# Sequence model with pooling, attention, mixed retention and stick-breaking heads, gated FFNs

A Trainium2 kernel in raw Bass, and a series of changes to it. Each change is traced through the code, then its result is given.

The kernel runs a pooling block, an attention block and two mixing layers, each followed by a gated FFN, as one sequence of numbered weight tiles. SP loads the main weight units into two `RAW` buffers. ACT copies each tile to `WH[made % 3]` and raises `hi`, and GpSimd (tiles below `BYDVE`) or DVE writes the rounding remainder to `WL`. PE multiplies both parts and raises `mm`, while ACT and DVE, reading its results out of rotating PSUM banks, and GpSimd, working in SBUF, do norms, activations and residuals. Later phases reuse the SBUF bytes of earlier ones, and hand-written semaphore waits order the engines; `Queue.wait_ge` drops a wait that the same engine has already met.

## The inputs

The reference program's inputs, by name, type and shape:

~~~text
x: float32 [1, 512, 1024]
c: float32 [1, 1024]
ada_w: float32 [2, 1024, 6144]
ada_b: float32 [2, 6144]
norm1_g: float32 [2, 1024]
norm2_g: float32 [2, 1024]
pool_w_in: float32 [1, 1024, 1024]
pool_w_grp: float32 [1, 4, 256, 256]
pool_scale: float32 [1, 1024]
pool_w_out: float32 [1, 1024, 1024]
kv_norm_g: float32 [1024]
kv_ada_w: float32 [1024, 2048]
kv_ada_b: float32 [2048]
w_kv: float32 [1024, 6144]
attn_w_q: float32 [1, 1024, 3072]
attn_w_o: float32 [1, 1024, 1024]
ffn_w_up: float32 [2, 1024, 5632]
ffn_conv_w: float32 [2, 3, 2816]
ffn_conv_b: float32 [2, 2816]
ffn_w_down: float32 [2, 2816, 1024]
final_g: float32 [1024]
norm1_g_2: float32 [2, 1024]
w_in_2: float32 [2, 1024, 3584]
ret_norm_g_2: float32 [2, 512]
sb_norm_g_2: float32 [2, 512]
w_out_2: float32 [2, 1024, 1024]
norm2_g_2: float32 [2, 1024]
w_gate_2: float32 [2, 1024, 2816]
w_up_2: float32 [2, 1024, 2816]
w_down_2: float32 [2, 2816, 1024]
final_g_2: float32 [1024]
~~~

## The kernel

This version passes the check below. Parts that the changes do not touch are left out, as marked.

~~~python
import math
import numpy as np
import concourse.bass as bass
from concourse import mybir
F32 = mybir.dt.float32
F32R = mybir.dt.float32r
ALU = mybir.AluOpType
ACT = mybir.ActivationFunctionType
AX_X = mybir.AxisListType.X
D, S, F, KC, FC, HC = 1024, 512, 2816, 8, 22, 11
NEG = -1.0e30
EPS = 1e-6
SLOT = 2048
WSLOT = HC * 128
GRP = 5
PAIR_TILES = [("w_kv", 0, "k"), ("attn_w_q", 0, "q"), ("w_kv", 1, "k"), ("attn_w_q", 1, "q"), ("w_kv", 2, "k"),
              ("attn_w_q", 2, "q"), ("w_kv", 0, "v"), ("w_kv", 1, "v"), ("w_kv", 2, "v")]
HEADS = [(kind, x) for x in range(4) for kind in "sr"]
HEAD_TILES = {"r": (("k", 4), ("q", 0), ("v", 8), ("g", 12)), "s": (("k", 20), ("q", 16), ("v", 24))}
def plan():
    def ada(name, layer, first, blocks):
        return [("ada", first + i, [(name, layer, 0, KC, b, 1) for b in blocks[i:i + 2]])
                for i in range(0, len(blocks), 2)]
    def pairs(tiles):
        return [("main", None, tiles[i:i + 2]) for i in range(0, len(tiles), 2)]
# ... lines 26 to 32 left out
    def square(name, layer, blocks):
        return [(name, layer, 0, KC, n, 1) for n in blocks]
    def ffn(gate, up, down, layer):
        out = []
        for half in range(2):
            for j in range(half * HC, half * HC + HC):
                out.append(("main", None, [(gate[0], layer, 0, KC, gate[1] + j, 1),
                                           (up[0], layer, 0, KC, up[1] + j, 1)]))
            out += [("main", None, [(down, layer, half * HC, HC, n, 1)]) for n in range(8)]
        return out
# ... lines 43 to 71 left out
def words(tile):
    return tile[3] * tile[5] * 128
COLS = [("ada_b", 96), ("kv_ada_b", 16), ("norm1_g", 16), ("norm2_g", 16), ("pool_scale", 8),
        ("kv_norm_g", 8), ("final_g", 8), ("norm1_g_2", 16), ("norm2_g_2", 16), ("final_g_2", 8),
        ("ret_norm_g_2", 8), ("sb_norm_g_2", 8), ("ffn_conv_w", 132), ("ffn_conv_b", 44)]
COL = {}
NCOL = 0
# ... lines 79 to 82 left out
    def pow2(m):
        start = 2.0 ** (-(2.0 ** -(math.log2(m) - 3)))
        return [start ** (i + 1) for i in range(m)]
# ... lines 86 to 114 left out
UNITS = plan()
USIZE = [sum(words(t) for t in u[2]) for u in UNITS]
UOFF = [0]
for _s in USIZE:
    UOFF.append(UOFF[-1] + 128 * _s)
TILES = [(u, j) for u, unit in enumerate(UNITS) if unit[0] == "main" for j in range(len(unit[2]))]
NTILE = len(TILES)
PLACE = [sum(1 for v in UNITS[:u] if v[0] == UNITS[u][0]) for u in range(len(UNITS))]
POOL0, FFN0, ATT0, WO0, FFN1, IN0, OUT0, FFN2, IN1, OUT1, FFN3 = (0, 17, 77, 149, 157, 217, 245, 253, 313, 341, 349)
BYDVE = 79
RES = {"pool": 0, FFN0: 8, WO0: 24, FFN1: 32, OUT0: 48, FFN2: 56, OUT1: 72, FFN3: 80}
POOLED = (3, 4, 5, 6, 7, 0, 1, 2)
GROUPS = (2, 3, 0, 1)
def mm_at(t):
    return t + 1 + (3 if t >= 7 else 0) + (3 if t >= 8 else 0)
def banks():
    every, n, of = (0, 1, 2, 3, 4, 5, 6), 0, {}
    def take(key, among=every):
        nonlocal n
        n += 1
        of[key] = among[n % len(among)]
# ... lines 136 to 155 left out
    take("norm3")
    for t in range(FFN1, IN0):
        take(t)
    for first, out, ffn, end in ((IN0, OUT0, FFN2, IN1), (IN1, OUT1, FFN3, NTILE)):
        for t in range(first, out):
            take(t, (0, 1))
# ... lines 162 to 169 left out
BANK = banks()
SL = slopes()
class Queue:
    def __init__(self, engine):
        self.engine, self.met = engine, {}
    def wait_ge(self, sem, value):
        if value > self.met.get(id(sem), 0):
            self.engine.wait_ge(sem, value)
            self.met[id(sem)] = value
class Core:
    def __init__(self, nc, stream, cd, colsd, xt, basd, attd, retd, out):
# ... lines 181 to 183 left out
        def at(name, offset, n, dt=F32):
            return nc.alloc_sbuf_tensor_at(name, [128, n], dt, offset=offset)
# ... lines 186 to 194 left out
        self.PS = [nc.alloc_psum_tensor(f"PS{i}", [128, 512], F32) for i in range(8)]
        self.AR = [at("AR0", 109632, SLOT), at("AR1", 117824, SLOT), at("AR2", 126016, SLOT)]
        self.COND = at("COND", 134208, 1024)
        early = {"SQ": [at(f"SQ{i}a", 138304 + 2048 * i, 512) for i in range(2)], "R": at("Ra", 142400, 512),
                 "T": [at(f"T{i}a", 144448 + 2048 * i, 512) for i in range(3)],
                 "V": [at(f"V{i}a", 150592 + 2048 * i, 512) for i in range(4)]}
        self.PH, self.PL = at("H2Ha", 158784, 4096, F32R), at("H2La", 175168, 4096, F32R)
        self.PU = [at(f"U{i}", 191552 + 2112 * i, 528) for i in range(2)]
        self.PV = [[at(f"V{j}{i}", 195776 + 4224 * i + 2112 * j, 528) for j in range(2)] for i in range(2)]
        self.AH, self.AL = at("H2Hb", 109632, 4096, F32R), at("H2Lb", 126016, 4096, F32R)
        self.ATT = at("ATT", 142400, 1152)
        self.QT = [at(f"QT{i}", 147008 + 6144 * i, 1536) for i in range(2)]
        self.KT = [at(f"KT{i}", 159296 + 6144 * i, 1536) for i in range(2)]
        self.VV = [at(f"VV{i}", 171584 + 6144 * i, 1536) for i in range(2)]
        self.OT, self.VF, self.STAT = at("OT", 183872, 4096), at("VF", 200256, 512), at("STAT", 202304, 16)
        self.AT = [at(f"T{i}b", 208512 + 2048 * i, 512) for i in range(3)]
        self.AV = [at(f"V{i}b", 214656 + 2048 * i, 512) for i in range(4)]
        self.SB = [at("SB0", 202368, 1536), at("SB1", 208512, 1536)]
        self.PT = [at("PT0", 214656, 1536), at("PT1", 220800, 1536)]
        late = {"SQ": [at(f"SQ{i}q", 109632 + 2048 * i, 512) for i in range(2)], "R": at("Rc", 113728, 512),
                "T": [at(f"T{i}c", 115776 + 2048 * i, 512) for i in range(3)],
                "V": [at(f"V{i}c", 121920 + 2048 * i, 512) for i in range(4)]}
        self.NORM = [early] * 3 + [late] * 6
        self.GH = [at("GHa", 158784, 5632, F32R), at("GHb", 130112, 5632, F32R)]
        self.GL = [at("GLa", 181312, 5632, F32R), at("GLb", 152640, 5632, F32R)]
        self.Y = [[at(f"Ya{i}", 203840 + 2048 * i, 512) for i in range(2)],
                  [at(f"Yb{i}", 175168 + 2048 * i, 512) for i in range(2)]]
        self.SI = [[at(f"SIa{i}", 207936 + 2048 * i, 512) for i in range(2)],
                   [at(f"SIb{i}", 179264 + 2048 * i, 512) for i in range(2)]]
        gh, gl = at("GHd", 113728, 5632, F32R), at("GLd", 136256, 5632, F32R)
        si = [at(f"SId{i}", 162880 + 2048 * i, 512) for i in range(2)]
        self.GH += [gh, gh]
        self.GL += [gl, gl]
        self.SI += [si, si]
        self.HH, self.HL = at("H2Hc", 113728, 4096, F32R), at("H2Lc", 130112, 4096, F32R)
        self.RT = at("RT", 146496, 3072)
        self.Q = [at(f"Q{i}", 158784 + 2048 * i, 512) for i in range(3)]
        self.K = [at(f"K{i}", 164928 + 2048 * i, 512) for i in range(3)]
        self.G = [at(f"G{i}", 171072 + 2048 * i, 512) for i in range(2)]
        self.W = [at(f"W{i}", 175168 + 2048 * i, 512) for i in range(3)]
        self.VR = at("VR", 181312, 512)
        self.TMP = {"k": at("TMP0", 183360, 512), "q": at("TMP1", 185408, 512)}
        self.AA, self.SPL = at("AA", 187456, 1280), at("SPL", 192576, 1280)
        self.SPH, self.SPO = at("SPH", 197696, 1280, F32R), at("SPO", 202816, 1280, F32R)
        self.KR = at("KR", 207936, 256, F32R)
        self.OB = [at(f"OB{i}", 208960 + 2048 * i, 512) for i in range(2)]
        self.OC = [at(f"OC{i}", 213056 + 2048 * i, 512) for i in range(2)]
        self.ONES = self.ONE128[:, :]
        self.IDENT, self.STRICT, self.MEANS = self.BAS[:, 0:128], self.BAS[:, 384:512], self.BAS[:, 512:576]
        self.ONE, self.EPSC = self.KON[:, 0:1], self.KON[:, 1:2]
        self.UNEGR, self.NONESR = self.KR[:, 0:128], self.KR[:, 128:256]
        self.COS, self.SIN = self.RT[:, 2048:2560], self.RT[:, 2560:3072]
        def sem(name):
            return nc.alloc_semaphore(name)
        self.raw, self.ara = [sem(f"raw{i}") for i in range(2)], [sem(f"ara{i}") for i in range(3)]
        self.d_c, self.d_co, self.d_bas, self.d_att, self.d_ret = (
            sem(n) for n in ("d_c", "d_co", "d_bas", "d_att", "d_ret"))
        self.d_x, self.d_out = [sem(f"d_x{i}") for i in range(2)], sem("d_out")
        self.kon, self.cond, self.ada, self.gain = sem("kon"), sem("cond"), sem("ada"), sem("gain")
        self.hi, self.lop, self.lod, self.mm = sem("hi"), sem("lop"), sem("lod"), sem("mm")
        self.sq, self.ssum, self.nmm, self.nln, self.nrs = (sem(n) for n in ("sq", "ssum", "nmm", "nln", "nrs"))
        self.sq2, self.ssum2, self.nmm2 = sem("sq2"), sem("ssum2"), sem("nmm2")
        self.nt, self.nv, self.nh, self.nld, self.nlp = (sem(n) for n in ("nt", "nv", "nh", "nld", "nlp"))
        self.res, self.xh, self.xl = sem("res"), sem("xh"), sem("xl")
        self.vstep, self.sstep, self.pstep = sem("vstep"), sem("sstep"), sem("pstep")
        self.pz, self.pu, self.p3, self.ph, self.pl, self.goh, self.gol = (
            sem(n) for n in ("pz", "pu", "p3", "ph", "pl", "goh", "gol"))
        self.ya, self.yc, self.sa, self.si, self.sp, self.gm, self.gh, self.gl = (
            sem(n) for n in ("ya", "yc", "sa", "si", "sp", "gm", "gh", "gl"))
        self.at, self.av1, self.ah1, self.ah0, self.av0, self.al0, self.al1 = (
            sem(n) for n in ("at", "av1", "ah1", "ah0", "av0", "al0", "al1"))
        self.qk, self.vf, self.vt, self.vv, self.s0, self.s1, self.b0, self.b4, self.ex, self.nd = (
            sem(n) for n in ("qk", "vf", "vt", "vv", "s0", "s1", "b0", "b4", "ex", "nd"))
        self.tr, self.pta, self.ptd, self.pv, self.ot, self.oh, self.olp, self.old = (
            sem(n) for n in ("tr", "pta", "ptd", "pv", "ot", "oh", "olp", "old"))
        self.t0, self.t1, self.t2, self.fac, self.xs = (sem(n) for n in ("t0", "t1", "t2", "fac", "xs"))
        self.kr, self.turn, self.tmp1, self.tmp2, self.rot, self.sinp, self.rq = (
            sem(n) for n in ("kr", "turn", "tmp1", "tmp2", "rot", "sinp", "rq"))
        self.sexp, self.mx, self.sqk, self.g0, self.vr, self.vrt, self.w = (sem(n) for n in ("sexp", "mx", "sqk", "g0", "vr", "vrt", "w"))
        self.zr, self.rd, self.ro, self.oo_r, self.rm, self.rc, self.rsq, self.gs = (
            sem(n) for n in ("zr", "rd", "ro", "oo_r", "rm", "rc", "rsq", "gs"))
# ... lines 276 to 282 left out
    def xk(self, k):
        return chunk(self.XT, k)
    def cols(self, name, i, n=1):
        return self.CO[:, COL[name] + i:COL[name] + i + n]
    def mod(self, first, n=8):
        return self.MOD[:, first:first + n]
    def low(self, t):
        return (self.lop, t + 1) if t < BYDVE else (self.lod, t + 1 - BYDVE)
    def squared(self, v, k):
        if k == 0:
            return self.SS
        return self.NORM[v]["SQ"][1 if k == 7 or (v != 4 and k % 2 == 0) else 0]
def chunk(buf, k):
    return buf[:, 512 * k:512 * k + 512]
def plain(ap):
    return ap
def permuted(ap):
    return ap.rearrange("p (r j) -> p j r", r=4)
def natural(ap):
    return ap.rearrange("p (j r) -> p j r", r=4)
OFF, WID = (0, 512, 896, 1152), (512, 384, 256, 128)
SBK = ((2, 0), (3, 0), (4, 0), (3, 384))
LBK = ((5, 0), (6, 0), (7, 0), (6, 384))
def pe_program(c):
    nc, q = c.nc, Queue(c.nc.tensor)
    PS = c.PS
    free = {}
    def vacate(b):
        if b in free:
            q.wait_ge(*free[b])
    def mm(out, weights, moving, start, stop):
        return nc.tensor.matmul(out, weights, moving, start=start, stop=stop, skip_group_check=True)
# ... lines 315 to 349 left out
    def turn4(b, blocks, sem):
        for n, block in enumerate(blocks):
            ins = nc.tensor.transpose(PS[b][:, 128 * n:128 * n + 128], block, c.IDENT)
        ins.then_inc(sem, 1)
# ... lines 354 to 361 left out
    def normed(a):
        return lambda k: (c.nlp, 4 * a + k // 2 + 1) if k % 2 else (c.nld, 4 * a + k // 2 + 1)
    def split(first):
        return lambda k: (c.xl, first + k + 1)
# ... lines 366 to 396 left out
    def ffn(f, t0, ready, scaled, mid=None):
        def freed(j, up):
            if up:
                return (c.gm, 22 * f + j + 1)
            return (c.yc, 22 * f + j + 1) if f < 2 else (c.sa, 22 * (f - 2) + j + 1)
        if scaled:
            group(t0, [(c.H1H, c.H1L, ready)] * 3, [freed(0, False), freed(0, True), freed(1, False)])
        for half in range(2):
            for jj in range(HC):
                j = half * HC + jj
                for up in range(2):
                    t = t0 + 30 * half + 2 * jj + up
                    if scaled and t < t0 + 3:
                        continue
                    gemm(t, c.H1H, c.H1L, ready, freed(j, up), mid if t == t0 else None)
            for n in range(8):
                gemm(t0 + 30 * half + 22 + n, c.GH[f], c.GL[f], lambda k: (c.gl, 22 * f + HC * half + k + 1),
                     (c.res, RES[t0] + 8 * half + n + 1))
    norm(1, BANK["norm1"])
    ffn(0, FFN0, normed(1), True)
    norm(2, BANK["norm2"])
    hq, hkv = (lambda k: (c.al0, k + 1)), (lambda k: (c.al1, k + 1))
    group(ATT0, [(c.AH, c.AL, hkv), (c.H1H, c.H1L, hq), (c.AH, c.AL, hkv)], [(c.qk, x + 1) for x in range(3)])
    def turn_v(p, g):
        q.wait_ge(c.vf, 3 * p + g + 1)
        vacate(5)
        q.wait_ge(c.d_bas, 16)
        turn4(5, [c.VF[:, 128 * n:128 * n + 128] for n in range(4)], c.vt)
        free[5] = (c.vv, 3 * p + g + 1)
    def scores(p, r):
        i, u = p % 2, 4 * p + r
        QT, KT = c.QT[i], c.KT[i]
        q.wait_ge(c.qk, 6 * p + 6)
        for hh in range(2):
            po = slice(64 * hh, 64 * hh + 64)
            vacate(2 + hh)
            mm(PS[2 + hh][:, :], QT[po, 128 * r:128 * r + 128], KT[po, 0:512], True, True).then_inc(c.s0, 1)
            if hh == 0:
                vacate(4)
            else:
                q.wait_ge(c.s1, 2 * u + 1)
            for g in (1, 2):
                o = 512 * g + 128 * r
                ins = mm(PS[4][:, 256 * hh + 128 * g - 128:256 * hh + 128 * g], QT[po, o:o + 128], KT[po, o:o + 128],
                         hh == 0 and g == 1, True)
            ins.then_inc(c.s1, 1)
            free[2 + hh] = (c.b0, 2 * u + hh + 1)
        free[4] = (c.b4, u + 1)
    def turn_p(p, r, x):
        u = 4 * p + r
        b = 6 + (3 * u + x) % 2 if p < 7 else (7, 2, 3)[x]
        q.wait_ge(c.nd, 2 * u + 2)
        vacate(b)
        turn4(b, [c.SB[u % 2][:, 512 * x + 128 * n:512 * x + 128 * n + 128] for n in range(4)], c.tr)
        free[b] = (c.ptd, u + 1) if x == 1 else (c.pta, 2 * u + (x == 2) + 1)
    def values(p, r):
        u = 4 * p + r
        VV, PT = c.VV[p % 2], c.PT[u % 2]
        q.wait_ge(c.pta, 2 * u + 2)
        q.wait_ge(c.ptd, u + 1)
        q.wait_ge(c.vv, 3 * p + 3)
        vacate(5)
        for x in range(6):
            g, kt = (0, x) if x < 4 else (x - 3, r)
            for hh in range(2):
                o = 512 * g + 128 * kt + 64 * hh
                ins = mm(PS[5][64 * hh:64 * hh + 64, 0:128], VV[:, o:o + 64],
                         PT[:, 768 * hh + 128 * x:768 * hh + 128 * x + 128], x == 0, x == 5)
        ins.then_inc(c.pv, 1)
        free[5] = (c.ot, u + 1)
    for t in range(72):
        p, x = divmod(t, 9)
        if p and x in (0, 2, 4, 7):
            for third in range(2):
                turn_p(p - 1, {0: 0, 2: 1, 4: 2, 7: 3}[x], third)
# ... lines 472 to 506 left out
    def ho(k):
        return (c.old if k % 2 else c.olp, k // 2 + 1)
# ... lines 509 to 525 left out
    def r2(l, x):
# ... lines 527 to 529 left out
        for y in range(4):
            q.wait_ge(c.rd, 4 * h + y + 1)
            ins = mm(PS[5][:, 128 * y:512], c.W[n % 3][:, 128 * y:128 * y + 128], c.AA[:, OFF[y]:OFF[y] + WID[y]],
                     y == 0, y == 3)
        ins.then_inc(c.ro, 1)
        free[5] = (c.oo_r, h + 1)
    def r3(l, x):
        h = 4 * l + x
        q.wait_ge(c.oo_r, h + 1)
        vacate(6)
        mm(PS[6][:, :], c.ONES, c.OB[1][:, :], True, True).then_inc(c.rm, 1)
        free[6] = (c.rc, h + 1)
    def s1(l, x):
        h, n = 4 * l + x, 2 * x % 3
        q.wait_ge(c.sqk, 2 * h + 2)
        products(l, x, c.K[n], c.Q[n], c.zs)
        for y in (0, 1, 2, 3):
            free[SBK[y][0]] = (c.zf, 4 * h + y + 1)
    def s2(l, x):
        h = 4 * l + x
        q.wait_ge(c.kr, l + 1)
        for y in (3, 2, 1, 0):
            b, c0 = LBK[y]
            vacate(b)
            for j in range(y, 4):
                q.wait_ge(c.spo, 4 * h + j + 1)
                out, key = PS[b][:, c0 + 128 * (j - y):c0 + WID[y]], c.UNEGR if j == y else c.NONESR
                mm(out, key, c.SPH[:, OFF[j]:OFF[j] + WID[j]], j == y and y != 1, j == 3)
                ins = mm(out, key, c.SPO[:, OFF[j]:OFF[j] + WID[j]], False, j == 3)
            ins.then_inc(c.lat, 1)
        for y in (3, 2, 1, 0):
            free[LBK[y][0]] = (c.laf, 4 * h + 4 - y)
    def s3(l, x):
# ... lines 563 to 565 left out
        for y in range(4):
            q.wait_ge(c.wst, 4 * h + 4 - y)
            ins = mm(PS[2][:, 128 * y:512], c.W[n % 3][:, 128 * y:128 * y + 128], c.AA[:, OFF[y]:OFF[y] + WID[y]],
                     y == 0, y == 3)
        ins.then_inc(c.so, 1)
        free[2] = (c.oo_s, h + 1)
    def finish(l, x, r):
# ... lines 573 to 575 left out
        vacate(b)
        mm(PS[b][:, :], c.ONES, c.OC[r][:, :], True, True).then_inc(c.fmm, 1)
        free[b] = (c.fln, n + 1)
    def turn_w(l, n):
        q.wait_ge(c.vr, 8 * l + n + 1)
        vacate(7)
        turn4(7, [c.VR[:, 128 * k:128 * k + 128] for k in range(4)], c.vrt)
        free[7] = (c.w, 8 * l + n + 1)
    def both():
# ... lines 585 to 588 left out
        free[6] = (c.t0, 1)
    for l, first, out, f, ffn0 in ((0, IN0, OUT0, 2, FFN2), (1, IN1, OUT1, 3, FFN3)):
        for t in range(28):
            x, ph = divmod(t, 7)
            if ph == 4:
                s1(l, x)
            elif ph == 6:
                s2(l, x)
# ... lines 597 to 621 left out
        def mixed(k):
            return (c.fl, 8 * l + (2 * k + 2 if k < 4 else 2 * k - 7))
        def hook(n):
# ... lines 625 to 629 left out
            elif n == 14:
                finish(l, 3, 1)
        group(out, [(c.HH, c.HL, mixed)] * 3, [(c.res, RES[out] + n + 1) for n in range(3)],
              (4, 0, 5, 1, 6, 2, 7, 3), 7, hook)
        for n in range(3, 8):
            gemm(out + n, c.HH, c.HL, mixed, (c.res, RES[out] + n + 1))
        ffn(f, ffn0, split(16 * l + 8), False, lambda k: norm(5 + 2 * l, 7) if k == 2 else None)
    norm(8, BANK["last"])
def act_program(c):
    nc, q = c.nc, Queue(c.nc.scalar)
    PS = c.PS
    made = 0
    def table(name):
        nc.scalar.preload_act_table_set(name + "_and_others")
    def act(out, src, fn=ACT.Copy, **kw):
        return nc.scalar.activation(out, src, fn, **kw)
    def prep(t):
        nonlocal made
        while made <= min(t, NTILE - 1):
            u, j = TILES[made]
            o, n = sum(words(x) for x in UNITS[u][2][:j]), words(UNITS[u][2][j])
            q.wait_ge(c.raw[PLACE[u] % 2], 16 * (PLACE[u] // 2 + 1))
            if made >= 3:
                q.wait_ge(c.mm, mm_at(made - 3))
            act(c.WH[made % 3][:, 0:n], c.RAW[PLACE[u] % 2][:, o:o + n]).then_inc(c.hi, 1)
            made += 1
# ... lines 656 to 671 left out
    def root(v, b, out):
# ... lines 673 to 676 left out
        act(out[:, :], out[:, :], ACT.Exp, scale=-0.5).then_inc(c.nrs, 1)
    def high(a, v, k, gains, shift):
        q.wait_ge(c.nt, 8 * a + k + 1)
        act(chunk(c.H1H, k), c.NORM[v]["T"][k % 3][:, :], ACT.Identity, scale=c.AB[:, gains + k:gains + k + 1],
            bias=c.mod(shift + k, 1)).then_inc(c.nh, 1)
    def split_x(k, gains, freed):
        q.wait_ge(c.mm, freed)
        act(chunk(c.H1H, k), c.xk(k), scale=gains[:, k:k + 1]).then_inc(c.xh, 1)
    table("silu")
    nc.scalar.dma_start(c.COND[:, :], c.cd.partition_broadcast(128)).then_inc(c.d_c, 16)
# ... lines 687 to 706 left out
    def pooled_high(i):
        n = POOLED[i]
        q.wait_ge(c.p3, i + 1)
        act(chunk(c.PH, n), c.PV[i % 2][(n // 2 + 1) % 2][:, 16:528]).then_inc(c.ph, 1)
# ... lines 711 to 731 left out
    def ffn(f, t0, v=None, late=None, gains=None):
        if f < 2:
            prep(t0 + 2)
            for n in range(3):
                prep(t0 + 3 + n)
        for half in range(2):
            for jj in range(HC):
                j, i = half * HC + jj, jj % 2
                ta = t0 + 30 * half + 2 * jj
                n = 22 * f + j + 1
                SI = c.SI[f][i]
                prep(ta + 2)
                if late and ta == t0:
                    late()
                if f < 2:
                    q.wait_ge(c.mm, mm_at(ta))
                    q.wait_ge(c.gl, n - 2 if jj > 1 else 0)
                    act(c.Y[f][i][:, :], PS[BANK[ta]][:, :], ACT.Identity,
                        scale=c.cols("ffn_conv_w", f * 66 + 44 + j), bias=c.cols("ffn_conv_b", f * 22 + j)
                        ).then_inc(c.ya, 1)
                    q.wait_ge(c.yc, n)
                    act(SI[:, :], c.Y[f][i][:, :], ACT.Silu).then_inc(c.si, 1)
                else:
                    q.wait_ge(c.sa, n - 44)
                    act(SI[:, :], SI[:, :], ACT.Silu).then_inc(c.si, 1)
                prep(ta + 3)
                q.wait_ge(c.gm, n)
                if half and jj == 0:
                    q.wait_ge(c.mm, mm_at(t0 + 29))
                act(chunk(c.GH[f], jj), SI[:, :]).then_inc(c.gh, 1)
            if half:
                table("natural_log_exp")
            for n in range(8):
                prep(t0 + 30 * half + 24 + n)
                if not half:
                    continue
                q.wait_ge(c.res, RES[t0] + 8 + n + 1)
                square(v, n)
                if f == 1:
                    square(v, n, True)
                if f == 3 and n in (2, 5):
                    act(c.xk(n), c.xk(n), scale=c.cols("final_g_2", n)).then_inc(c.gained, 1)
                if gains is not None:
                    split_x(n, gains, mm_at(t0 + 51))
    prep(FFN0 + 2)
    root(1, BANK["norm1"], c.NORM[1]["R"])
# ... lines 778 to 787 left out
    for k in range(8):
        T = c.AT[k % 3][:, :]
# ... lines 790 to 818 left out
    def o_copy(p, r):
        q.wait_ge(c.pv, 4 * p + r + 1)
        act(c.OT[:, 512 * p + 128 * r:512 * p + 128 * r + 128], PS[5][:, 0:128]).then_inc(c.ot, 1)
# ... lines 822 to 850 left out
                scale=0.125 if what == "q" else 1.0).then_inc(c.qk, 1)
        if t >= 69:
            out_high(2 * (t - 69))
            out_high(2 * (t - 69) + 1)
    p_copy(7, 0, 0)
    p_copy(7, 0, 2)
    v_copy(7, 2)
    out_high(6)
    prep(WO0 + 2)
    exps(7, 1)
    o_copy(7, 0)
    for r in (1, 2):
        p_copy(7, r, 0)
        p_copy(7, r, 2)
        exps(7, r + 1)
        o_copy(7, r)
    p_copy(7, 3, 0)
    p_copy(7, 3, 2)
    o_copy(7, 3)
    out_high(7)
    for n in range(3):
        prep(WO0 + 3 + n)
    for n in range(8):
        prep(WO0 + n + 2)
        q.wait_ge(c.res, RES[WO0] + n + 1)
        square(3, n)
    prep(FFN1 + 2)
    root(3, BANK["norm3"], c.NORM[3]["R"])
    q.wait_ge(c.mm, mm_at(FFN1 - 1))
    for k in range(8):
        high(2, 3, k, 32, 72)
    table("silu")
    q.wait_ge(c.gain, 9)
    ffn(1, FFN1, 4, gains=c.AB[:, 0:8])
    def s1(h):
        q.wait_ge(c.zs, h + 1)
        q.wait_ge(c.ro, h)
        for y in range(4):
            b, c0 = SBK[y]
            act(c.AA[:, OFF[y]:OFF[y] + WID[y]], PS[b][:, c0:c0 + WID[y]], ACT.Abs).then_inc(c.abs, 1)
        for y in range(4):
            a = c.AA[:, OFF[y]:OFF[y] + WID[y]]
            q.wait_ge(c.abs, 4 * h + y + 1)
            act(a, a, ACT.Exp, scale=-1.0).then_inc(c.sexp, 1)
            q.wait_ge(c.sexp, 4 * h + y + 1)
            act(a, a, ACT.Ln, bias=c.ONE).then_inc(c.lnp, 1)
        q.wait_ge(c.lat, 4 * h)
        for y in range(4):
            q.wait_ge(c.msk, 4 * h + y + 1)
            act(c.SPH[:, OFF[y]:OFF[y] + WID[y]], c.SPL[:, OFF[y]:OFF[y] + WID[y]]).then_inc(c.sph, 1)
    def s2(h):
        for y in (3, 2, 1, 0):
            a = c.AA[:, OFF[y]:OFF[y] + WID[y]]
            q.wait_ge(c.laf, 4 * h + 4 - y)
            act(a, a, ACT.Exp).then_inc(c.wex, 1)
    def s3(h):
        q.wait_ge(c.so, h + 1)
        q.wait_ge(c.fl, 2 * h - 1)
        act(c.OB[0][:, :], PS[2][:, :]).then_inc(c.oo_s, 1)
        q.wait_ge(c.oo_s, h + 1)
        act(c.OC[0][:, :], c.OB[0][:, :], ACT.Square).then_inc(c.ssq, 1)
    def r2(h):
        q.wait_ge(c.ro, h + 1)
        q.wait_ge(c.fl, 2 * h)
        act(c.OB[1][:, :], PS[5][:, :]).then_inc(c.oo_r, 1)
    def r3(h):
        q.wait_ge(c.rc, h + 1)
        act(c.OC[1][:, :], c.OB[1][:, :], ACT.Square).then_inc(c.rsq, 1)
    def gate(h):
        table("silu")
        g = c.G[h % 2]
        q.wait_ge(c.g0, h + 1)
        act(g[:, :], g[:, :], ACT.Silu).then_inc(c.gs, 1)
        table("natural_log_exp")
    def finish(h, r):
        n = 2 * h + r
        OB, OC = c.OB[r], c.OC[r]
        q.wait_ge(c.fmm, n + 1)
        act(OC[:, :], PS[6 if r else 7][:, :], ACT.Ln, bias=c.EPSC, scale=1.0 / 128).then_inc(c.fln, 1)
        q.wait_ge(c.fln, n + 1)
        act(OC[:, :], OC[:, :], ACT.Exp, scale=-0.5).then_inc(c.frs, 1)
        q.wait_ge(c.fg if r else c.fy, h + 1 if r else n + 1)
        act(chunk(c.HH, h % 4 if r else 4 + h % 4), OB[:, :]).then_inc(c.fh, 1)
    def w_copy(l, n):
        q.wait_ge(c.vrt, 8 * l + n + 1)
        if n >= 3:
            q.wait_ge(c.so if n % 2 else c.ro, 4 * l + (n - 3) // 2 + 1)
        act(c.W[n % 3][:, :], PS[7][:, :]).then_inc(c.w, 1)
    def both():
        root(4, 7, c.SS)
        T = c.NORM[4]["SQ"][0][:, :]
        q.wait_ge(c.t1, 1)
        act(T, T, ACT.Ln, bias=c.EPSC, scale=1.0 / D).then_inc(c.sstep, 1)
        q.wait_ge(c.sstep, 1)
        act(T, T, ACT.Exp, scale=-0.5).then_inc(c.t2, 1)
    for l, first, out, f, ffn0 in ((0, IN0, OUT0, 2, FFN2), (1, IN1, OUT1, 3, FFN3)):
        prep(first + 2)
        q.wait_ge(c.mm, mm_at(first - 1))
        act(c.KR[:, :], c.BAS[:, 128:384]).then_inc(c.kr, 1)
        for t in range(28):
            x, ph = divmod(t, 7)
            h = 4 * l + x
            if ph == 4:
                s1(h)
            elif ph == 6:
                s2(h)
            elif ph == 0 and x:
                s3(h - 1)
            elif ph == 1 and x:
                gate(h - 1)
                finish(h - 1, 0)
            prep(first + t + 2)
            if t == 0:
                if l == 0:
                    both()
                else:
                    q.wait_ge(c.gl, 66)
                    q.wait_ge(c.sp, 22)
                    root(6, 7, c.SG)
            elif ph == 3:
                w_copy(l, 2 * x)
                if x:
                    finish(h - 1, 1)
            elif ph == 6:
                w_copy(l, 2 * x + 1)
            elif ph == 1 and x:
                r2(h - 1)
            elif ph == 2 and x:
                r3(h - 1)
            if ph in (3, 4):
                tp, b = c.TMP["k" if ph == 3 else "q"], BANK[first + t]
                q.wait_ge(c.mm, mm_at(first + t))
                q.wait_ge(c.rq, 2 * h - 4 + ph - 1)
# ... lines 984 to 995 left out
        for n in range(8):
            prep(out + n + 2)
            q.wait_ge(c.res, RES[out] + n + 1)
            square(5 + 2 * l, n)
            split_x(n, c.cols("norm2_g_2", 8 * l, 8), mm_at(out - 1))
        prep(ffn0 + 2)
        def late():
# ... lines 1003 to 1009 left out
def dve_program(c):
    nc, q = c.nc, Queue(c.nc.vector)
    PS = c.PS
    made, unit, adas, steps = 0, 0, 0, 0
    def tt(out, a, b, op):
        return nc.vector.tensor_tensor(out, a, b, op)
    def stt(out, a, s, b, op0, op1):
        return nc.vector.scalar_tensor_tensor(out, a, s, b, op0, op1)
# ... lines 1018 to 1035 left out
    def prep(t):
        nonlocal made, unit
        while made <= min(t, NTILE - 1):
            u, j = TILES[made]
            while unit < u:
                if UNITS[unit][0] == "ada":
                    modulation(unit)
                unit += 1
            if made >= BYDVE:
                o, n, i = sum(words(x) for x in UNITS[u][2][:j]), words(UNITS[u][2][j]), made % 3
                q.wait_ge(c.hi, made + 1)
                tt(c.WL[i][:, 0:n], c.RAW[PLACE[u] % 2][:, o:o + n], c.WH[i][:, 0:n].bitcast(F32), ALU.subtract
                   ).then_inc(c.lod, 1)
            made += 1
    def gains(n, first, name, i, scale, count=8):
        q.wait_ge(c.ada, adas)
        q.wait_ge(c.d_co, 16)
        stt(c.AB[:, first:first + count], c.mod(scale, count), 1.0, c.cols(name, i, count), ALU.add, ALU.mult
            ).then_inc(c.gain, 1)
        q.wait_ge(c.gain, n)
# ... lines 1056 to 1061 left out
    def scale(a, v, k, gains, shift):
        T, V = c.NORM[v]["T"][k % 3], c.NORM[v]["V"][k % 4]
        q.wait_ge(c.nrs, v + 1)
        q.wait_ge(c.nh, 8 * a + k - 2 if k >= 3 else 8 * a)
        tt(T[:, :], c.xk(k), c.NORM[v]["R"][:, :], ALU.mult).then_inc(c.nt, 1)
        q.wait_ge(c.nt, 8 * a + k + 1)
        q.wait_ge(c.nlp, 4 * a + (k - 4) // 2 + 1 if k >= 4 and k % 2 else 4 * a)
        q.wait_ge(c.nld, 4 * a + (k - 4) // 2 + 1 if k >= 4 and k % 2 == 0 else 4 * a)
        nc.vector.tensor_scalar(V[:, :], T[:, :], c.AB[:, gains + k:gains + k + 1], c.mod(shift + k, 1), ALU.mult,
                                ALU.add).then_inc(c.nv, 1)
    def low(a, v, k):
# ... lines 1073 to 1077 left out
    def residual(first, n, t, gate=None):
# ... lines 1079 to 1084 left out
        q.wait_ge(c.res, first + n + 1)
    def split_x(first, k, gains):
        q.wait_ge(c.xh, first + k + 1)
        stt(chunk(c.H1L, k), c.xk(k), gains[:, k:k + 1], chunk(c.H1H, k).bitcast(F32), ALU.mult, ALU.subtract
            ).then_inc(c.xl, 1)
    for k in range(8):
        add_square(0, k)
    prep(0)
    for i in range(4):
        gains(i + 1, 2 * i, "norm1_g", 2 * i, 8 + 2 * i, 2)
        scale(0, 0, 2 * i, 0, 0)
        scale(0, 0, 2 * i + 1, 0, 0)
# ... lines 1097 to 1138 left out
    def ffn(f, t0, v=None, gate=None, gains=None):
        if f < 2:
            prep(t0 + 2)
            for n in range(3):
                prep(t0 + 3 + n)
        for half in range(2):
            for jj in range(HC):
                j, i = half * HC + jj, jj % 2
                ta = t0 + 30 * half + 2 * jj
                n = 22 * f + j + 1
                SI = c.SI[f][i]
                prep(ta + 2)
                if f < 2:
                    Y, P = c.Y[f][i], PS[BANK[ta]]
                    w = [c.cols("ffn_conv_w", f * 66 + 22 * x + j) for x in range(3)]
                    q.wait_ge(c.ya, n)
                    step(stt(Y[:, 1:512], P[:, 0:511], w[1], Y[:, 1:512], ALU.mult, ALU.add))
                    stt(Y[:, 2:512], P[:, 0:510], w[0], Y[:, 2:512], ALU.mult, ALU.add).then_inc(c.yc, 1)
                else:
                    q.wait_ge(c.mm, mm_at(ta))
                    q.wait_ge(c.nrs, 6 if f == 2 else 8)
                    tt(SI[:, :], PS[BANK[ta]][:, :], c.SG[:, :], ALU.mult).then_inc(c.sa, 1)
                prep(ta + 3)
                q.wait_ge(c.mm, mm_at(ta + 1))
                if f < 2:
                    q.wait_ge(c.si, n)
                else:
                    q.wait_ge(c.sp, n - 44)
                tt(SI[:, :], SI[:, :], PS[BANK[ta + 1]][:, :], ALU.mult).then_inc(c.gm, 1)
                q.wait_ge(c.gh, n)
                tt(chunk(c.GL[f], jj), SI[:, :], chunk(c.GH[f], jj).bitcast(F32), ALU.subtract).then_inc(c.gl, 1)
            for n in range(8):
                t = t0 + 30 * half + 22 + n
                prep(t + 2)
                residual(RES[t0] + 8 * half, n, t, gate)
                if not half:
                    continue
                add_square(v, n)
                if f == 1 and n:
                    q.wait_ge(c.sq2, n + 1)
                    q.wait_ge(c.ssum2, n - 1)
                    tt(c.SG[:, :], c.SG[:, :], c.NORM[v]["SQ"][0 if n == 7 else 1][:, :], ALU.add).then_inc(c.ssum2, 1)
                if gains is not None:
                    split_x(16 * f - 16, n, gains)
    gains(5, 8, "norm2_g", 0, 32)
    prep(FFN0 + 2)
    scale(1, 1, 0, 8, 24)
    for k in range(8):
        if k < 7:
            scale(1, 1, k + 1, 8, 24)
        low(1, 1, k)
    ffn(0, FFN0, 2, 40)
    gains(6, 16, "norm1_g", 8, 56)
    gains(7, 24, "kv_norm_g", 0, 104)
    gains(8, 32, "norm2_g", 8, 80)
    prep(ATT0 + 2)
    def scale_kv(k):
        T = c.AT[k % 3]
        q.wait_ge(c.nrs, 3)
        q.wait_ge(c.mm, mm_at(ATT0 - 1))
        q.wait_ge(c.av0, k - 2)
        tt(T[:, :], c.xk(k), c.SG[:, :], ALU.mult).then_inc(c.at, 1)
        q.wait_ge(c.at, k + 1)
        q.wait_ge(c.al1, k - 1)
        nc.vector.tensor_scalar(c.AV[(2 * k + 1) % 4][:, :], T[:, :], c.AB[:, 24 + k:25 + k], c.mod(96 + k, 1),
                                ALU.mult, ALU.add).then_inc(c.av1, 1)
    scale_kv(0)
    for k in range(8):
        if k < 7:
            scale_kv(k + 1)
        q.wait_ge(c.av1, k + 1)
        q.wait_ge(c.ah1, k + 1)
        tt(permuted(chunk(c.AL, k)), c.AV[(2 * k + 1) % 4][:, :], permuted(chunk(c.AH, k)).bitcast(F32), ALU.subtract
           ).then_inc(c.al1, 1)
    prep(ATT0 + 2)
    for n in range(3):
        prep(ATT0 + 3 + n)
    def scores(p, r):
# ... lines 1217 to 1222 left out
        for hh in range(2):
            head, o, z = 2 * p + hh, 768 * hh, 8 * (u % 2) + 4 * hh
            q.wait_ge(c.s0, 2 * u + hh + 1)
            stt(sb[:, o:o + 512], c.ATT[:, 128 * (3 - r):128 * (3 - r) + 512], float(SL[0][head]), PS[2 + hh][:, :],
                ALU.mult, ALU.add).then_inc(c.b0, 1)
            q.wait_ge(c.s1, 2 * u + 2)
            for g in (1, 2):
                ins = stt(sb[:, o + 384 + 128 * g:o + 512 + 128 * g], c.ATT[:, 768 + 128 * g:896 + 128 * g],
# ... lines 1231 to 1298 left out
    ffn(1, FFN1, 4, 88, c.AB[:, 0:8])
    prep(IN0 + 2)
    def both():
        T = c.NORM[4]["SQ"][0][:, :]
# ... lines 1303 to 1308 left out
        tt(c.SG[:, :], T, c.SS[:, :], ALU.mult).then_inc(c.fac, 1)
    def s1(h):
        q.wait_ge(c.abs, 4 * h + 4)
        q.wait_ge(c.lat, 4 * h)
        for y in range(4):
            b, c0 = SBK[y]
            z, a, s = PS[b][:, c0:c0 + WID[y]], c.AA[:, OFF[y]:OFF[y] + WID[y]], c.SPL[:, OFF[y]:OFF[y] + WID[y]]
            q.wait_ge(c.lnp, 4 * h + y + 1)
            stt(s, z, 0.0, a, ALU.max, ALU.add).then_inc(c.spl, 1)
            q.wait_ge(c.spl, 4 * h + y + 1)
            tt(a, z, s, ALU.subtract).then_inc(c.zf, 1)
            q.wait_ge(c.zf, 4 * h + y + 1)
            tt(s[:, 0:128], s[:, 0:128], c.STRICT, ALU.mult).then_inc(c.msk, 1)
        for y in range(4):
            o = slice(OFF[y], OFF[y] + WID[y])
            q.wait_ge(c.sph, 4 * h + y + 1)
            tt(c.SPO[:, o], c.SPL[:, o], c.SPH[:, o].bitcast(F32), ALU.subtract).then_inc(c.spo, 1)
    def s2(h):
        for y in (3, 2, 1, 0):
            b, c0 = LBK[y]
            a = c.AA[:, OFF[y]:OFF[y] + WID[y]]
            q.wait_ge(c.lat, 4 * h + (3 if y == 3 else 4 - y))
            tt(a, a, PS[b][:, c0:c0 + WID[y]], ALU.add).then_inc(c.laf, 1)
            q.wait_ge(c.wex, 4 * h + 4 - y)
            tt(a[:, 0:128], a[:, 0:128], c.STRICT, ALU.mult).then_inc(c.wst, 1)
    def r1(h):
# ... lines 1335 to 1337 left out
        for y in range(4):
            b, c0 = SBK[y]
            tt(c.AA[:, OFF[y]:OFF[y] + WID[y]], PS[b][:, c0:c0 + WID[y]],
               c.RT[:, 512 * (h % 4):512 * (h % 4) + WID[y]], ALU.mult).then_inc(c.rd, 1)
    def r3(h):
        q.wait_ge(c.rm, h + 1)
        stt(c.OB[1][:, :], PS[6][:, :], -1.0 / 128, c.OB[1][:, :], ALU.mult, ALU.add).then_inc(c.rc, 1)
    def finish(h, r):
        n = 2 * h + r
        OB, out = c.OB[r][:, :], h % 4 if r else 4 + h % 4
        q.wait_ge(c.frs, n + 1)
        stt(OB, OB, c.cols("ret_norm_g_2" if r else "sb_norm_g_2", h), c.OC[r][:, :], ALU.mult, ALU.mult
            ).then_inc(c.fy, 1)
        if r:
            q.wait_ge(c.fy, n + 1)
            q.wait_ge(c.gs, h + 1)
            tt(OB, OB, c.G[h % 2][:, :], ALU.mult).then_inc(c.fg, 1)
        q.wait_ge(c.fh, n + 1)
        tt(chunk(c.HL, out), OB, chunk(c.HH, out).bitcast(F32), ALU.subtract).then_inc(c.fl, 1)
    for l, first, out, f, ffn0 in ((0, IN0, OUT0, 2, FFN2), (1, IN1, OUT1, 3, FFN3)):
        for t in range(28):
            x, ph = divmod(t, 7)
            h = 4 * l + x
            if ph == 4:
                s1(h)
            elif ph == 6:
                s2(h)
# ... lines 1365 to 1375 left out
            P = PS[BANK[first + t]][:, :]
# ... lines 1377 to 1385 left out
            elif ph in (2, 5):
                q.wait_ge(c.vrt, 8 * l + n)
                tt(c.VR[:, :], P, c.SG[:, :], ALU.mult).then_inc(c.vr, 1)
            elif ph in (3, 4):
                q.wait_ge(c.tmp2, 2 * h + ph - 2)
# ... lines 1391 to 1409 left out
        for n in range(8):
            prep(out + n + 2)
            residual(RES[out], n, out + n)
            add_square(5 + 2 * l, n)
            split_x(16 * l + 8, n, c.cols("norm2_g_2", 8 * l, 8))
        prep(ffn0 + 2)
        ffn(f, ffn0, 6 + 2 * l, None, None if l else c.cols("norm1_g_2", 8, 8))
# ... lines 1417 to 1419 left out
def pool_program(c):
    nc, q = c.nc, Queue(c.nc.gpsimd)
    made = 0
    def tt(out, a, b, op):
        return nc.gpsimd.tensor_tensor(out, a, b, op)
    def prep(t):
        nonlocal made
        while made <= min(t, BYDVE - 1):
            u, j = TILES[made]
            o, n, i = sum(words(x) for x in UNITS[u][2][:j]), words(UNITS[u][2][j]), made % 3
            q.wait_ge(c.hi, made + 1)
            tt(c.WL[i][:, 0:n], c.RAW[PLACE[u] % 2][:, o:o + n], c.WH[i][:, 0:n].bitcast(F32), ALU.subtract
               ).then_inc(c.lop, 1)
            made += 1
# ... lines 1434 to 1472 left out
    for l in range(2):
        for x in range(4):
            h = 4 * l + x
            for n, (what, bufs) in enumerate((("k", c.K), ("q", c.Q))):
                dst, tp = bufs[(2 * x + 1) % 3][:, :], c.TMP[what][:, :]
                q.wait_ge(c.tmp2, 2 * h + n + 1)
                q.wait_ge(c.turn, l + 1)
# ... lines 1480 to 1483 left out
        for n in range(22):
            SI = c.SI[2][n % HC % 2][:, :]
# ... lines 1486 to 1491 left out
def sp_program(c):
# ... lines 1493 to 1511 left out
    nc.sync.dma_start(c.BAS[:, :], c.basd).then_inc(c.d_bas, 16)
    after = {TILES[t][0]: t for t in (ATT0 + 5, IN0 + 5, IN1 + 5)}
    for u in range(4, len(UNITS)):
        load(u)
# ... lines 1516 to 1519 left out
        elif u in after:
            q.wait_ge(c.mm, mm_at((IN0 if after[u] == IN0 + 5 else IN1) - 1))
            nc.sync.dma_start(c.RT[:, :], c.retd).then_inc(c.d_ret, 16)
    done = {k: n + 1 for n, k in enumerate((0, 1, 3, 4, 6, 7))}
    for k in (0, 1, 3, 2, 4, 6, 7, 5):
# ... lines 1525 to 1556 left out
def kernel(**inputs):
# ... lines 1558 to 1564 left out
    args = [nc.dram_tensor(n, a.shape, F32, kind="ExternalInput").ap() for n, a in arrays.items()]
    y = nc.dram_tensor("y", (D, S), F32, kind="ExternalOutput").ap()
# ... lines 1567 to 1570 left out
~~~

## The check

Each version is built for the chip and then run in the instruction-level simulator with its race detector on. The run must end, and the outputs must be finite and agree with the reference within bounds. A version can fail by a data race (a PSUM bank conflict among them), a semaphore race, a deadlock, NaN or inf, wrong values, a read of memory that it has not written, or a refusal by the build. The simulator fills memory that was never written with NaN and refuses most reads of bytes that still belong to an earlier tile.

## Change 1, to the kernel above

~~~diff
--- before.py
+++ after.py
@@ -226,19 +226,19 @@
         self.GH += [gh, gh]
         self.GL += [gl, gl]
         self.SI += [si, si]
-        self.HH, self.HL = at("H2Hc", 113728, 4096, F32R), at("H2Lc", 130112, 4096, F32R)
-        self.RT = at("RT", 146496, 3072)
-        self.Q = [at(f"Q{i}", 158784 + 2048 * i, 512) for i in range(3)]
-        self.K = [at(f"K{i}", 164928 + 2048 * i, 512) for i in range(3)]
-        self.G = [at(f"G{i}", 171072 + 2048 * i, 512) for i in range(2)]
-        self.W = [at(f"W{i}", 175168 + 2048 * i, 512) for i in range(3)]
-        self.VR = at("VR", 181312, 512)
-        self.TMP = {"k": at("TMP0", 183360, 512), "q": at("TMP1", 185408, 512)}
-        self.AA, self.SPL = at("AA", 187456, 1280), at("SPL", 192576, 1280)
-        self.SPH, self.SPO = at("SPH", 197696, 1280, F32R), at("SPO", 202816, 1280, F32R)
-        self.KR = at("KR", 207936, 256, F32R)
-        self.OB = [at(f"OB{i}", 208960 + 2048 * i, 512) for i in range(2)]
-        self.OC = [at(f"OC{i}", 213056 + 2048 * i, 512) for i in range(2)]
+        self.HH, self.HL = at("H2Hc", 115456, 4096, F32R), at("H2Lc", 132096, 4096, F32R)
+        self.RT = at("RT", 148480, 3072)
+        self.Q = [at(f"Q{i}", 160768 + 2048 * i, 512) for i in range(3)]
+        self.K = [at(f"K{i}", 166912 + 2048 * i, 512) for i in range(3)]
+        self.G = [at(f"G{i}", 173056 + 2048 * i, 512) for i in range(2)]
+        self.W = [at(f"W{i}", 177152 + 2048 * i, 512) for i in range(3)]
+        self.VR = at("VR", 183296, 512)
+        self.TMP = {"k": at("TMP0", 185344, 512), "q": at("TMP1", 187392, 512)}
+        self.AA, self.SPL = at("AA", 189440, 1280), at("SPL", 194560, 1280)
+        self.SPH, self.SPO = at("SPH", 199680, 1280, F32R), at("SPO", 204800, 1280, F32R)
+        self.KR = at("KR", 209920, 256, F32R)
+        self.OB = [at(f"OB{i}", 210944 + 2048 * i, 512) for i in range(2)]
+        self.OC = [at(f"OC{i}", 215040 + 2048 * i, 512) for i in range(2)]
         self.ONES = self.ONE128[:, :]
         self.IDENT, self.STRICT, self.MEANS = self.BAS[:, 0:128], self.BAS[:, 384:512], self.BAS[:, 512:576]
         self.ONE, self.EPSC = self.KON[:, 0:1], self.KON[:, 1:2]
@@ -944,7 +944,8 @@
         q.wait_ge(c.sstep, 1)
         act(T, T, ACT.Exp, scale=-0.5).then_inc(c.t2, 1)
     for l, first, out, f, ffn0 in ((0, IN0, OUT0, 2, FFN2), (1, IN1, OUT1, 3, FFN3)):
-        prep(first + 2)
+        if l == 0:
+            prep(first + 2)
         q.wait_ge(c.mm, mm_at(first - 1))
         act(c.KR[:, :], c.BAS[:, 128:384]).then_inc(c.kr, 1)
         for t in range(28):
~~~

The change moves the buffers of the last two mixing layers, from `HH` through `OC`, to higher addresses, and runs ACT's `prep(first + 2)` ahead of the `KR` copy for `l == 0` only. Two things are to be checked: whether each moved buffer is written only after every access to older buffers sharing its new bytes has finished, and whether tile `IN1 + 2` still reaches `WH` in time.

In their new places `HH` through `OC` follow one another without overlap from byte 115456 to 219136, above the late `SQ` buffers, which end at 113728. These bytes held attention's `AH` through `PT0`, then the late `R`, `T` and `V` of norm 3, then FFN1's `GHb`, `GLb`, `Yb` and `SIb`; FFN2's `GHd`, `GLd` and `SId` use part of them between the layers. Each FFN chunk ends with a `gl` increment after `gm` and `gh`, and the last down tile needs `gl` at 44 in FFN1 and 66 in FFN2.

FFN1's input is computed from what attention and norm 3 left, so completion of tile `first - 1` follows all those accesses. The `RT` load and the `KR` copy wait for exactly that tile, and `TMP` waits for `mm_at(first + t)`; the other moved buffers are filled from results of these later tiles. Going back, FFN2's first `SI` write waits for `mm_at(253)`, behind the matmuls on `HH` and `HL`.

FFN2 ends with `prep(t0 + 61)`, tile 314. Tile 315 waits for `mm_at(315 - 3)`, the same count as `mm_at(IN1 - 1)`. At `t == 0` no head step precedes `prep(first + t + 2)`, so 315 follows one copy later.

Verdict: it passes the check.

Result: the version passed the check.

## Change 2, to the kernel above

~~~diff
--- before.py
+++ after.py
@@ -944,7 +944,8 @@
         q.wait_ge(c.sstep, 1)
         act(T, T, ACT.Exp, scale=-0.5).then_inc(c.t2, 1)
     for l, first, out, f, ffn0 in ((0, IN0, OUT0, 2, FFN2), (1, IN1, OUT1, 3, FFN3)):
-        prep(first + 2)
+        if l == 0:
+            prep(first + 2)
         q.wait_ge(c.mm, mm_at(first - 1))
         act(c.KR[:, :], c.BAS[:, 128:384]).then_inc(c.kr, 1)
         for t in range(28):
~~~

The change makes `act_program` call `prep(first + 2)` ahead of the `KR` copy only when `l` is 0, leaving the second layer to the `prep` calls inside its tile loop. Two things are to be checked: whether the wait for `mm_at(IN1 - 1)` can be met before tile `IN1 + 2` is prepared, and whether a later `prep` writes that tile to `WH` before any engine depends on it.

In the second layer `first` is 313, so `mm_at(first - 1)` concerns tile 312, FFN2's last down tile. ACT's final call in `ffn` is `prep(t0 + 30 * half + 24 + n)` with `t0 = 253`, `half = 1`, `n = 7`: tile 314. All weights through 312 have therefore been copied to `WH`. DVE's last `prep(t + 2)` there also stops at 314 and needs `hi` at 315, which ACT has supplied. ACT then waits for `res` at 56 + 16 = 72, the residual of tile 312. Nothing behind the `mm` wait feeds tile 312, so it can be met.

Tile 315 carries its own wait in `prep`, `mm_at(made - 3)`, which is `mm_at(312)`: the very count the `KR` copy waits for. After that copy the loop starts with `x = 0` and `ph = 0`; none of `s1`, `s2`, `s3` or `gate` runs ahead of `prep(first + t + 2)`, which is `prep(315)`.

`hi` reaches 316 after one extra ACT copy. `made` still advances through the same tiles in the same order, so each waiter on `hi` finds its tile.

Verdict: it passes the check.

Result: the version passed the check.

## Change 3, to the kernel above

This one passes the check and is taken as given; later changes start from it.

~~~diff
--- before.py
+++ after.py
@@ -882,6 +882,7 @@
     table("silu")
     q.wait_ge(c.gain, 9)
     ffn(1, FFN1, 4, gains=c.AB[:, 0:8])
+    prep(IN0 + 2)
     def s1(h):
         q.wait_ge(c.zs, h + 1)
         q.wait_ge(c.ro, h)
~~~

## Change 4, on top of change 3

~~~diff
--- before.py
+++ after.py
@@ -433,8 +433,6 @@
             mm(PS[2 + hh][:, :], QT[po, 128 * r:128 * r + 128], KT[po, 0:512], True, True).then_inc(c.s0, 1)
             if hh == 0:
                 vacate(4)
-            else:
-                q.wait_ge(c.s1, 2 * u + 1)
             for g in (1, 2):
                 o = 512 * g + 128 * r
                 ins = mm(PS[4][:, 256 * hh + 128 * g - 128:256 * hh + 128 * g], QT[po, o:o + 128], KT[po, o:o + 128],
@@ -945,7 +943,6 @@
         q.wait_ge(c.sstep, 1)
         act(T, T, ACT.Exp, scale=-0.5).then_inc(c.t2, 1)
     for l, first, out, f, ffn0 in ((0, IN0, OUT0, 2, FFN2), (1, IN1, OUT1, 3, FFN3)):
-        prep(first + 2)
         q.wait_ge(c.mm, mm_at(first - 1))
         act(c.KR[:, :], c.BAS[:, 128:384]).then_inc(c.kr, 1)
         for t in range(28):
~~~

The change removes PE's wait on `s1` between the two heads in `scores`, and removes ACT's `prep(first + 2)` at the head of the layer loop. Two things are to be checked: whether the two heads' matmuls into `PS[4]`, from different partition halves of `QT` and `KT`, are kept apart without that wait, and whether tiles `IN0 + 2` and `IN1 + 2` still reach `WH` in time.

In `scores`, `po = slice(64 * hh, 64 * hh + 64)` starts head 0's operands at partition 0 and head 1's at partition 64, which makes two row tiles of one 64-row tiling. Head 0 writes columns 0–255 of `PS[4]`, head 1 columns 256–511, each over all 128 partitions. `s1` rises to `2 * u + 1` on head 0's second block, and only the removed line made PE wait for it before head 1's blocks.

What remains between the heads is `vacate(3)` and a matmul into `PS[3]`. That `vacate` waits for an earlier reader of bank 3; `vacate(4)` runs only for `hh == 0`. The Trainium skill's PSUM page says that different row tiles may not access one bank at the same time and that software must synchronize them, so issue order does not separate them. Head 1's first block and head 0's second block meet unordered in bank 4, in the same quadrants: a collision.

The tiles hold. `prep(IN0 + 2)` follows `ffn(1, ...)`, and `prep(first + t + 2)` at `t == 0` makes `IN1 + 2`, whose own wait is `mm_at(IN1 - 1)`.

Verdict: it fails with a data race.

Result: the version failed with a data race.

~~~text
PsumBankConflict: PSUM bank conflict (core 0): PE WRITE(PS4) and the earlier PE WRITE(PS4) both use PSUM bank 4, partitions 0-31, and nothing orders them: the earlier instruction is PE instruction #2203 and engine PE is only synchronized with PE instructions through #2190. PSUM collision: two Tensor Engine matmuls from different row tiles (stationary operands at SBUF partitions 0 and 64, tiling mode 64x128) write the same PSUM bank quadrant (partitions 0-127 and 0-127) without ordering. The PE array runs different row tiles of one tiling mode concurrently; on trn2 this is NRT error 1004 (PSUM_COLLISION) at 4 or more fp32 columns per matmul and silently wrong sums at 1-2 columns. Order the two with a semaphore wait, or put them on different banks. (neuron-cc's scheduler fences such pairs, in a pass concourse does not run; Tile serializes the accesses to each PSUM bank.)
[cut]
~~~
